# A change to a kernel

A Trainium2 kernel in raw Bass. Each change is traced through the code before it is run; then its result is given, and at the end why.

## The inputs

From the reference program:

~~~python
D_MODEL = 2048
BATCH = 1
SEQ = 256
DEPTH = 1
RET_HEADS = 4
RET_HEAD_DIM = 256
RET_WIDTH = RET_HEADS * RET_HEAD_DIM
RET_CHUNK = 128
RET_ROPE_THETA = 10000.0
MOBA_HEADS = 8
MOBA_HEAD_DIM = 128
MOBA_WIDTH = MOBA_HEADS * MOBA_HEAD_DIM
MOBA_BLOCK = 256
MOBA_TOPK = 3
MOBA_Q_CHUNK = 64
ROPE_THETA = 500000.0
ROT_DIM = MOBA_HEAD_DIM // 4
D_FF = 5632
CONV_WIDTH = 3
EPS = 1e-6
IN_SIZES = (RET_WIDTH, RET_WIDTH, RET_WIDTH, RET_WIDTH,
            MOBA_WIDTH, MOBA_WIDTH, MOBA_WIDTH,
            D_MODEL, D_MODEL)
IN_TOTAL = sum(IN_SIZES)
BRANCH_WIDTH = 1024
N_BRANCH = 3
A_HEADS = 8
A_KV_HEADS = 2
A_HEAD_DIM = 128
A_WIDTH = A_HEADS * A_HEAD_DIM
IDX_HEADS = 16
IDX_DIM = 64
TOPK_MAX = 256
IDX_SCALE = (IDX_DIM ** -0.5) * (IDX_HEADS ** -0.5)
A_SCALE = A_HEAD_DIM ** -0.5
B_HEADS = 8
B_Q_RANK = 512
B_KV_RANK = 256
B_NOPE = 128
B_ROPE = 64
B_QK_DIM = B_NOPE + B_ROPE
B_V = 128
B_WIDTH = B_HEADS * B_V
B_SCALE = B_QK_DIM ** -0.5
ROPE_THETA_2 = 10000.0
def setup_inputs(seed=0):
    out = dict(first_inputs(seed))
    for name, value in second_inputs(seed + 1).items():
        if name != "x":
            out[name + "_2"] = value
    return out
def setup_inputs(seed=0):
    import zlib
    import numpy as np
    out = dict(_drawn_inputs(seed))
    spreads = {}
    factors = {'ret_norm_w': 3.061,
     'conv_b': 6.304,
     'norm_g_2': 5.932,
     'mem_norm_g_2': 8.0,
     'a_q_norm_g_2': 8.0,
     'a_k_norm_g_2': 8.0,
     'b_q_lat_norm_g_2': 8.0,
     'b_kv_lat_norm_g_2': 8.0,
     'b_q_norm_g_2': 8.0,
     'b_k_norm_g_2': 8.0,
     'c_q_norm_g_2': 8.0,
     'c_k_norm_g_2': 8.0}
    for name, (base, spread) in spreads.items():
        noise = np.random.default_rng([zlib.crc32(name.encode()), seed]).standard_normal(out[name].shape)
        drawn = base * np.exp(spread * noise) if base else spread * noise
        out[name] = __import__('jax').numpy.asarray(drawn.astype(out[name].dtype))
    for name, factor in factors.items():
        out[name] = (out[name] * factor).astype(out[name].dtype)
    return out
~~~

## The kernel

This version passes the check below. Parts that the changes do not touch are left out, as marked.

~~~python
from contextlib import ExitStack
import concourse.bass as bass
import numpy as np
from concourse import mybir
F32 = mybir.dt.float32
F32R = mybir.dt.float32r
I32 = mybir.dt.int32
ALU = mybir.AluOpType
ACT = mybir.ActivationFunctionType
AX_X = mybir.AxisListType.X
ds = bass.ds
P = 128
D = 2048
S = 256
T = S // P
FF = 5632
CH = 512
GK = 2
# ... lines 19 to 24 left out
W = 1024
NCH = D // CH
GD = KT // GK
GW = W // P // GK
FB = FF // CH
FT = CH // P
# ... lines 31 to 33 left out
NBIAS = NCH * 3
POSN = 64 + S
PHASES = [
    ("moba_proj", 6 * GD, 6), ("ret_proj", 8 * GD, 8), ("merge_moba", NCH * (GD + GW), 2 * NCH),
    ("gates_ret", NCH * GD, NCH), ("up_ret", NCH * GW, NCH), ("out1", NCH * GD, NCH), ("mem0", GD, 1),
    ("ffn", (FB * 3 - 1) * GD, 0), ("mem1", GD, 1), ("ffn_down", GD, 0), ("mem2", 2 * GD, 2),
    ("c_proj", 4 * GD, 4), ("a_proj", 8 * GD, 8), ("b_proj", 3 * GD, 3),
    ("gates_b0", GD, 1), ("merge_c", NCH * (GD + GW), 2 * NCH), ("b_up", 3 * 2 + 4, 7), ("gates_b1", GD, 1),
    ("merge_a", NCH * (GD + GW), 2 * NCH), ("gates_b", 2 * GD, 2), ("up_b", NCH * GW, NCH), ("out2", NCH * GD, NCH)]
# ... lines 43 to 103 left out
        self.base, self.i, self.per = base, i, per
    def count(self, k=0):
        return self.base + k + self.i * self.per if self.per else self.base + k
# ... lines 107 to 113 left out
        self.wait, self.sem, self.total, self.k, self.i, self.per = wait, sem, 0, 0, 0, 0
# ... lines 115 to 119 left out
        self.total, self.k, self.i, self.per = self.total + self.k, 0, i, per
    def leave(self, n):
        assert self.k == self.per, (self.k, self.per)
        self.total, self.k, self.i, self.per = self.total + n * self.per, 0, 0, 0
def build(nc, x_in, mem_in, w_stream, params, final_w, pos_pack, constants, out):
    with ExitStack() as ctx:
# ... lines 126 to 138 left out
        X = sb("X", [P, T, D], F32, at_x)
        HT = sb("HT", [P, KT, 2, S], F32R, at_ht)
        PA = sb("PA", [P, T, 4096], F32, at_pa)
        PAC = sb("PAC", [P, 8, T, CH], F32, at_pa)
# ... lines 143 to 149 left out
        SGX = sb("SGX", [P, NCH * T * CH], F32, at_sgx)
# ... lines 151 to 166 left out
        SG = {"merge_moba": sb("SG_MOBA", [P, T, CH], F32, at_u2), "merge_c": sb("SG_C", [P, T, CH], F32, at_u2 + 12 * KB),
              "merge_a": sb("SG_A", [P, T, CH], F32, at_pa + 12 * KB)}
        TMP = sb("TMP", [P, T, CH], F32, at_pa + 16 * KB)
# ... lines 170 to 183 left out
        RAW = sb("RAW", [P, RING, GK, CH], F32, take(16 * KB))
        WH = sb("WH", [P, RING, GK, CH], F32R, take(16 * KB))
        WL = sb("WL", [P, RING, GK, CH], F32R, take(16 * KB))
# ... lines 187 to 203 left out
        def con(name, rows=P):
            o, n = CON[name]
            return CONST[0:rows, o:o + n]
# ... lines 207 to 209 left out
        def gate_chunk(col):
            return SGX[:, ds(col * T, T * CH)].rearrange("p (t n) -> p t n", t=T)
        ident = con("ident")
        IK, IW, KV_LAT, KPE = slice(0, 64), 64, slice(80, 336), slice(336, 400)
        PB_KV, PB_Z, PB_KPE = slice(512, 768), 768, slice(768 + W, 768 + W + 64)
        def rows(dram):
            return dram.rearrange("(t p) d -> p t d", p=P)
# ... lines 217 to 230 left out
        x_loaded = sem("x_loaded")
# ... lines 232 to 269 left out
        bias_stored = sem("bias_stored")
# ... lines 271 to 305 left out
        BIAS_AT = (2, 4, 7, 10, 12, 15)
# ... lines 307 to 312 left out
        def merged_tiles(p):
            c, r = p // GW - 1, p % GW
            return [4 * c + 2 * (r - 1), 4 * c + 2 * (r - 1) + 1] if r in (1, 2) and c >= 0 else []
        @block.sync
        def _(sp):
            for t in range(T):
                sp.dma_start(X[:, t], rows(x_in)[:, t]).then_inc(x_first[t], 16)
# ... lines 320 to 332 left out
        def _(pool):
            def hold(sem, value):
                pool.wait_ge(sem, value)
                pool.sem_inc(pool_held, 1)
# ... lines 337 to 465 left out
        def _(pe):
# ... lines 467 to 527 left out
            def head_scores(br, H):
                pe.wait_ge(qkt_ready, H.count(1))
                last = len(br["d"]) - 1
                if br is RET:
                    for s, cols in enumerate((slice(0, S), slice(S, CAUS))):
                        for c in range(2):
                            ins = pe.matmul(PS[:, 6, cols], QKT[:, 1, c, s * P:(s + 1) * P], QKT[:, 0, c, s * P:S],
                                            start=c == 0, stop=c == last)
                    ins.then_inc(scores, 1)
                    pe.sem_inc(pt_done, 1)
# ... lines 538 to 570 left out
            pe.sem_inc(qk_tr, 1)
            pe.sem_inc(idx_tr, 1)
            pe.sem_inc(bias_done, 2)
# ... lines 574 to 587 left out
            product_loop("merge_moba", NCH, [(GD, HT), (GW, U[1])], ret_step)
            def bias_step(i, p):
                if p not in BIAS_AT:
                    return
                k = At(BIAS_AT.index(p), i, len(BIAS_AT))
# ... lines 593 to 602 left out
            pe.wait_ge(bias_copied, NBIAS + 1)
            def up_steps(name, chunks_before):
                def steps(p):
                    if merged_tiles(p):
                        pe.wait_ge(merged_ready, chunks_before + p // GW)
                        transposes(name, MERGED[name], merged_tiles(p))
                return steps
            def out_steps(name, chunks_before):
                def steps(p):
                    if p in (1, 2):
                        pe.wait_ge(merged_ready, chunks_before + NCH)
                        transposes(name, MERGED[name], merged_tiles(NCH * GW + p))
# ... lines 615 to 618 left out
            straight("up_ret", NCH, GW, U[0], up_steps("merged1", 0))
# ... lines 620 to 699 left out
            def index_step(_, p):
# ... lines 701 to 710 left out
                elif p % 2 == 0 and p // 2 <= PAIRS:
# ... lines 712 to 714 left out
                    for j in range(2):
                        q = slice(64 * j, 64 * j + 64)
# ... lines 717 to 732 left out
            product_loop("merge_c", 2, [(GD, HT), (GW, U[0])] * 2, a_step)
# ... lines 734 to 745 left out
            product_loop("merge_a", NCH, [(GD, HT), (GW, U[1])], b_step)
            products("gates_b", [(GD, HT)] * 2, 0)
            pe.wait_ge(head_out, HEADS + 1)
            straight("up_b", NCH, GW, U[2], up_steps("merged2", NCH))
# ... lines 750 to 752 left out
        def _(act):
# ... lines 754 to 764 left out
            def evacuations(name, g, i, p, per_iter, dst, func=ACT.Copy):
                if p % GD == GD - 1:
# ... lines 767 to 770 left out
                    act.activation(dst(i * (per_iter * CH) + c * CH if n.per else c * CH), PS[:, pair:pair + 2, :],
# ... lines 772 to 777 left out
                        split(g, p + RING)
                        evacuations(name, g, i, p, 2, dst, func)
                        if steps:
                            steps(i, p)
                ch.leave(iters - first)
            def mean_squares(pairs, scale, done, junk=None):
                for n, (src, acc) in enumerate(pairs):
                    o = junk if junk is not None else PS[:, 4:8, :].rearrange("p b n -> p (b n)")
                    ins = act.activation(o, src, ACT.Square, scale=scale, accum_out=acc)
                    if n + 1 < len(pairs):
                        link(ins)
                ins.then_inc(done, 1)
            def transposed(name, dst, ks, gain):
                for k in ks:
                    at = TR[name] + k
                    act.wait_ge(tr_done, at + 1)
                    act.activation(dst[:, k, 0, :], PS[:, 4 + at % 4, 0:S], ACT.Copy,
                                   scale=par(gain, k) if gain else 1.0).then_inc(tr_hi, 1)
            def head_transpose(br, H, gains, parts=2):
                act.wait_ge(qk_tr, H.count(2))
                for a in range(parts):
                    whole = len(set(br["d"])) == 1 and not gains
                    for c, n in enumerate([P] if whole else br["d"]):
                        w = S * len(br["d"]) if whole else S
                        dst = QKT[:, a].rearrange("p c s -> p (c s)")[0:n, c * S:c * S + w]
                        ins = act.activation(dst, PS[0:n, 4 + a, c * S:c * S + w], ACT.Copy,
                                             scale=par(gains[a], c) if gains and c < PAR[gains[a]][1] else 1.0)
                ins.then_inc(qkt_ready, 1)
            def head_exp(br, H, M):
                act.wait_ge(maxima, M.count(1))
                cut = P if br["causal"] else S
                end = CAUS if br["causal"] else 2 * S
                act.activation(PR[:, 0:cut], SC[:, 0:cut], ACT.Exp, bias=NM[:, 0:1], accum_out=RS[:, 0:1])
                act.activation(PR[:, cut:end], SC[:, cut:end], ACT.Exp, bias=NM[:, 1:2], accum_out=RS[:, 1:2]).then_inc(probs, 1)
            def head_probs(br, H):
                act.wait_ge(pt_done, H.count(1))
                n = CAUS if br["causal"] else 512
                act.activation(PT[:, 0:n], PS[:, 7, 0:n], ACT.Copy).then_inc(pt_ready, 1)
            def head_output(br, H, h):
                act.wait_ge(ot_done, H.count(1))
                nd = br["dv"] // P
                for c in range(nd):
                    dst = U[br["u"]][:, ds(h * nd + c, 1), 0, :]
                    ins = act.activation(dst, PS[:, 5:6, c * S:(c + 1) * S], ACT.Copy,
                                         scale=par("ret", h * nd + c) if br is RET else 1.0)
                ins.then_inc(ot_hi, 1)
            def head_squares(br, N):
                act.wait_ge(qk_raw, N.count(1))
                d = sum(br["d"])
                mean_squares([(QK[:, a, t, 0:d], MS[:, 2 * a + t:2 * a + t + 1]) for a in range(2) for t in range(T)],
                             float(d) ** -0.5, qk_ms, JK[:, 0:d])
            def head_steps(br, H, M, h, gains=None, at=(0, 1, 3, 6), parts=2):
                return dict(zip(at, (lambda: head_transpose(br, H, gains, parts), lambda: head_exp(br, H, M),
                                     lambda: head_probs(br, H), lambda: head_output(br, H, h))))
            act.dma_start(CONST[:, 0:NFIRST], constants[:, 0:NFIRST]).then_inc(con_loaded, 16)
# ... lines 833 to 838 stand in the diff
                ins = act.activation(PS[:, 4 * t:4 * t + 4, :].rearrange("p b n -> p (b n)"), X[:, t, :], ACT.Square,
                                     scale=D ** -0.5, accum_out=MS[:, t:t + 1])
            ins.then_inc(norm_ms, 1)
            act.dma_start(CONST[:, NFIRST:NCON], constants[:, NFIRST:NCON]).then_inc(tables_loaded, 16)
            act.dma_start(POSI[:], pos_pack[:, POSN:POSN + 2]).then_inc(pos_loaded, 16)
            act.dma_start(DECAY[:].rearrange("p h n -> p (h n)"), constants[:, NCON:]).then_inc(decay_loaded, 16)
            act.wait_ge(par_loaded, 16)
            split(At(0), 0)
            transposed("h1", HT, pairs_ahead(0), "attn")
            for j in range(1, RING):
                split(At(0), j)
            g = At(GROUP0["moba_proj"])
            for p in range(2 * GD):
                if 0 < p < GD:
                    transposed("h1", HT, pairs_ahead(p), "attn")
                split(g, p + RING)
                evacuations("moba_proj", g, 0, p, 2, lambda c: MQKV[:, :, ds(c, CH)])
            act.activation(REL[:, 0, :], par("rel", 0, 32), ACT.Copy).then_inc(rel_hi, 1)
            act.wait_ge(ang_ready, 1)
            act.wait_ge(tables_loaded, 16)
            for a in range(2):
                act.activation(ROPE[:, 1, a], ANG[:, 0], ACT.Sin)
                ins = act.activation(ROPE[:, 0, a], ANG[:, 1], ACT.Sin, scale=-1.0, bias=con("hpi"))
            ins.then_inc(rope_ready, 1)
            project("moba_proj", 3, lambda c: MQKV[:, :, ds(c, CH)], first=1)
            def moba_step(i, p):
                for r in range(2):
                    st = head_steps(MOBA, At(MOBA0 + r, i, 2), At(r, i, 2), i * 2 + r, None, (2, 3, 5, 7))
                    if p - 8 * r in st:
                        st[p - 8 * r]()
            project("ret_proj", 4, lambda c: PA[:, :, ds(c, CH)], moba_step)
            act.wait_ge(prod_free, 2 + PROD0["merge_moba"])
            act.activation(PA[:, :, 3 * W:4 * W], PA[:, :, 3 * W:4 * W], ACT.Silu).then_inc(gate_ready, 1)
            def merge(name, iters, chunks, links=0, steps=None):
                per = chunks * (GD + GW)
                with act.Fori(0, iters) as i:
                    ch.enter(i, links)
                    g = At(GROUP0[name], i, per)
                    for p in range(per):
                        split(g, p + RING)
                        if steps:
                            steps(i, p)
                        b, r = p // (GD + GW), p % (GD + GW)
                        if r == GD - 1:
                            n = At(PROD0[name] + 2 * b, i, 2 * chunks)
                            act.wait_ge(group_used, g.count(p + 1))
                            act.wait_ge(prod_free, n.count(2))
                            pair = 2 * (n.base % 2)
                            act.activation(SG[name][:], PS[:, pair:pair + 2, :], ACT.Sigmoid).then_inc(prod_free, 1)
                ch.leave(iters)
            def ret_step(i, p):
                H = At(RET0, i, 1)
                if p == 4:
                    head_transpose(RET, H, None)
                elif p == 7:
                    act.wait_ge(pv_done, H.count(1))
                    mean_squares([(PS[:, 4, t * 256:(t + 1) * 256], MS[:, t:t + 1]) for t in range(T)], 1 / 16.0, o_ms, JK[:])
                elif p == 10:
                    head_output(RET, H, i)
            act.wait_ge(head_out, RET0 + 1)
            act.dma_start(POSB[:], pos_pack[:, 0:POSN]).then_inc(pos_loaded, 16)
            merge("merge_moba", NCH, 1, 1, ret_step)
            def bias_step(i, p):
                if p not in BIAS_AT:
                    return
# ... lines 904 to 922 stand in the diff
                    for t in range(T):
                        ins = act.activation(JUNK[:, t, :], MEMR[:, t, :], ACT.Square, scale=D ** -0.5, accum_out=MS[:, t:t + 1])
                    ins.then_inc(norm_ms, 1)
            def chunk_squares(c):
                act.wait_ge(prod_free, 2 + PROD0["out1"] + c + 1)
                if c == 0:
                    act.wait_ge(norm_ms, 2)
                for t in range(T):
                    ins = act.activation(JUNK[:, t, c * CH:(c + 1) * CH], X[:, t, c * CH:(c + 1) * CH], ACT.Square,
                                         scale=D ** -0.5, accum_out=MSC[:, t, c:c + 1])
                return ins
            for p in range(NCH * GD):
                split(At(GROUP0["out1"]), p + RING)
                if p in (1, 2):
                    transposed("merged1", HT, merged_tiles(NCH * GW + p), None)
                if p == 3:
                    act.dma_start(FINALW[:], final_w.partition_broadcast(P)).then_inc(fw_loaded, 16)
                if 4 <= p < 4 + KT:
                    transposed("mem", MEMT, [p - 4], "mem")
                if p % GD == 1 and p > GD:
                    chunk_squares(p // GD - 1)
            for p in range(GD):
                g = At(GROUP0["mem0"])
                evacuations("mem0", g, 0, p, 1, lambda c: CKV[:, :, c:c + CH])
                split(g, p + RING)
                if p == 0:
                    chunk_squares(NCH - 1).then_inc(x_sq, 1)
                if p >= 4:
                    transposed("h2", HT, [2 * p - 8, 2 * p - 7], "ffn")
            def up_copy(u, end, f, tile):
                act.wait_ge(group_used, end)
                if tile.per or tile.base >= FT:
                    act.wait_ge(ffn_sum, tile.count(1 - FT))
                act.activation(FC[:, f, :], PS[:, 4 * (u.base % 2) + f, 0:S], ACT.Copy).then_inc(ffn_copied, 1)
            def silu(tile, f, blk):
                act.wait_ge(ffn_conv, tile.count(1))
                act.activation(FA[:, f, :], FY[:, f % 2, :], ACT.Silu).then_inc(ffn_silu, 1)
            def block_hi(blk, end):
                act.wait_ge(ffn_prod, blk.count(1))
                if end is not None:
                    act.wait_ge(group_used, end)
                act.activation(ACTT[:, :, 0, :], FP[:], ACT.Copy).then_inc(ffn_hi, 1)
            g0 = GROUP0["ffn"]
            for p in range(2 * GD):
                if p < 4:
                    transposed("h2", HT, [8 + 2 * p, 9 + 2 * p], "ffn")
                split(At(g0), p + RING)
                if p == 7:
                    for f in range(FT):
                        up_copy(At(0), g0 + GD, f, At(f))
                if 9 <= p <= 12:
                    silu(At(p - 9), p - 9, None)
            for f in range(FT):
                up_copy(At(1), g0 + 2 * GD, f, At(FT + f))
            with act.Fori(0, FB - 1) as b:
                g = At(g0 + 2 * GD, b, 3 * GD)
                for p in range(3 * GD):
                    split(g, p + RING)
                    if p == 4:
                        block_hi(At(0, b, 1), g.count())
                    if p in (7, 15):
                        for f in range(FT):
                            up_copy(At(2 + p // 8, b, 4), g.count(p + 1), f, At(8 + p // 8 * FT + f, b, 8))
                    if 9 <= p <= 12:
                        silu(At(8 + p - 9, b, 8), p - 9, None)
            for p in range(GD):
                g = At(GROUP0["mem1"])
                split(g, p + RING)
                if p == FT:
                    block_hi(At(FB - 1), g.count())
                evacuations("mem1", g, 0, p, 1, lambda c: CKV[:, :, CH + c:CH + c + CH])
            for p in range(GD):
                split(At(GROUP0["ffn_down"]), p + RING)
            for p in range(2 * GD):
                g = At(GROUP0["mem2"])
                split(g, p + RING)
                if p == 0:
                    act.wait_ge(x_done, 1)
                    mean_squares([(X[:, t, :], MS[:, t:t + 1]) for t in range(T)], D ** -0.5, norm_ms)
                if p in (4, 5):
                    act.wait_ge(x_done, p - 2)
                    ins = act.activation(PS[:, 4:8, :].rearrange("p b n -> p (b n)"), X[:, p - 4, :], ACT.Square,
                                         scale=D ** -0.5, accum_out=MST[:, 0, 0, p - 4:p - 3])
                    if p == 4:
                        link(ins)
                    else:
                        ins.then_inc(norm_ms, 1)
                if p >= 8 and p % 2 == 0:
                    cols = slice((p // 2 - 4) * CH, (p // 2 - 3) * CH)
                    act.dma_start(rows(x_scratch)[:, :, cols], X[:, :, cols]).then_inc(x_stored, 16)
                transposed("h3", HT, h3_tiles(p), "norm2")
                evacuations("mem2", g, 0, p, 2, lambda c: CKV[:, :, 2 * CH + c:3 * CH + c])
            act.wait_ge(x_stored, 16 * NCH)
            project("c_proj", 2, lambda c: PB[:, :, ds(c, CH)])
            act.wait_ge(prod_free, 2 + PROD0["a_proj"])
            act.activation(PB[:, :, W:2 * W], PB[:, :, W:2 * W], ACT.Silu).then_inc(gate_ready, 1)
            def c_step(i, p):
                if p == 0:
                    head_squares(CMEM, At(0, i, 1))
                st = head_steps(CMEM, At(C0, i, 1), At(8, i, 1), i, ("cq", "ck"), (4, 6, 9, 14))
                if p in st:
                    st[p]()
            with act.Fori(0, 4) as i:
                ch.enter(i, 3)
                g = At(GROUP0["a_proj"], i, 2 * GD)
                for p in range(2 * GD):
                    split(g, p + RING)
                    if p % GD == GD - 1:
                        c = p // GD
                        dst = PAC[:, ds(i * 2 + c, 1)].rearrange("p a t n -> p (a t) n")
                        evacuate(At(PROD0["a_proj"] + c, i, 2), g.count(p + 1), dst)
# ... lines 1034 to 1040 stand in the diff
            squares = [(PAC[:, h // 4, t, h % 4 * P:(h % 4 + 1) * P], MST[:, 0, t, h:h + 1]) for h in range(8) for t in range(T)]
            squares += [(PAC[:, 2, t, h * P:(h + 1) * P], MST[:, 1, t, h:h + 1]) for h in range(2) for t in range(T)]
            def index_step(p):
                if p == 0:
                    act.wait_ge(idx_tr, 2)
                    act.activation(QKT[:, 1, 0, :], PS[:, 5, 0:S], ACT.Copy).then_inc(idx_ready, 1)
                elif p % 2 and p // 2 < PAIRS:
                    act.wait_ge(idx_tr, p // 2 + 3)
                    act.activation(QKT[:, 0, 0, :], PS[:, 4, 0:S], ACT.Copy).then_inc(idx_ready, 1)
                elif p % 2 == 0 and p // 2 <= PAIRS:
                    k = p // 2 - 1
                    act.wait_ge(idx_dots, k + 1)
                    act.wait_ge(idx_sum, k + 1)
                    act.activation(SC[:, 0:CAUS], PS[:, 6, 0:CAUS], ACT.Relu)
                    act.activation(PR[:, 0:CAUS], PS[:, 7, 0:CAUS], ACT.Relu).then_inc(idx_relu, 1)
                elif p == TOPK_AT:
                    act.activation(PAC[:, 3:5], PAC[:, 3:5], ACT.Silu).then_inc(gate_ready, 1)
                elif p > TOPK_AT:
                    for src, acc in squares[4 * (p - TOPK_AT - 1):4 * (p - TOPK_AT)]:
                        link(act.activation(JK[:, 0:P], src, ACT.Square, scale=P ** -0.5, accum_out=acc))
            act.wait_ge(prod_free, 2 + PROD0["b_proj"])
            for p in range(3 * GD):
                g = At(GROUP0["b_proj"])
                split(g, p + RING)
                evacuations("b_proj", g, 0, p, 3, lambda c: PB[:, :, c + (PB_Z - CH if c else 0):c + (PB_Z if c else CH)])
                index_step(p)
            act.sem_inc(a_ms, 1)
            def gates_b(name, chunk, count, steps=None):
                for p in range(count * GD):
                    split(At(GROUP0[name]), p + RING)
                    evacuations(name, At(GROUP0[name]), 0, p, count, lambda c: gate_chunk(chunk * CH + c), ACT.Sigmoid)
                    if steps:
                        steps(p)
            def latent_squares(p):
                if p == 0:
                    act.wait_ge(prod_free, 2 + PROD0["gates_b0"])
                    for t in range(T):
                        act.activation(PS[:, 4 + 2 * t, :], PB[:, t, 0:512], ACT.Square, scale=512 ** -0.5, accum_out=MS[:, t:t + 1])
                        act.activation(PS[:, 5 + 2 * t, 0:256], PAC[:, 7, t, KV_LAT], ACT.Square, scale=1 / 16.0,
                                       accum_out=MS[:, 2 + t:3 + t])
                        ins = act.activation(PS[:, 5 + 2 * t, 256:320], PAC[:, 7, t, KPE], ACT.Square, scale=192 ** -0.5,
                                             accum_out=MS[:, 4 + t:5 + t])
                    ins.then_inc(lat_ms, 1)
                elif p == 2:
                    act.activation(PB[:, :, PB_Z:PB_Z + W], PB[:, :, PB_Z:PB_Z + W], ACT.Silu).then_inc(gate_ready, 1)
                elif 4 <= p < 7:
                    transposed("lat", LATT, [2 * p - 8, 2 * p - 7], "lat")
            gates_b("gates_b0", 0, 1, latent_squares)
            def a_step(i, p):
                r = p // 6
                st = head_steps(ASP, At(A0 + r, i, 4), At(12 + r, i, 4), i * 4 + r, ("aq", "ak"), (0, 1, 3, 5), 1 if r else 2)
                if p - 6 * r in st:
                    st[p - 6 * r]()
            merge("merge_c", 2, 2, 0, a_step)
            g0, n0 = GROUP0["b_up"], PROD0["b_up"]
            scale = 192 ** -0.5
            def square_q(c):
                act.wait_ge(prod_free, 2 + n0 + c + 1)
                cols = slice(c * CH, (c + 1) * CH)
                return act.activation(SQQ[:, :, cols], QB[:, :, cols], ACT.Square, scale=scale)
            def square_k(c):
                act.wait_ge(prod_free, 2 + n0 + 3 + c + 1)
                src = KVB[:, :, c * CH:(c + 1) * CH].rearrange("p t (h d) -> p t h d", h=2)[:, :, :, 0:P]
                return act.activation(SQK[:, :, 2 * c:2 * c + 2, :], src, ACT.Square, scale=scale)
            for p in range(10):
                split(At(g0), p + RING)
                if p == 0:
                    act.wait_ge(head_out, A0 + 8 + 1)
                    act.wait_ge(prod_free, 2 + n0)
                if p < 6 and p % 2:
                    evacuate(At(n0 + p // 2), g0 + p + 1, QB[:, :, p // 2 * CH:(p // 2 + 1) * CH])
                if p in (2, 4):
                    square_q(p // 2 - 1)
                if p >= 6:
                    evacuate(At(n0 + 3 + p - 6), g0 + p + 1, KVB[:, :, (p - 6) * CH:(p - 5) * CH])
                if p == 6:
                    square_q(2).then_inc(bq_sq, 1)
                if p > 6:
                    square_k(p - 7)
            square_k(3).then_inc(bk_sq, 1)
            gates_b("gates_b1", 1, 1)
            def b_step(i, p):
                r = p // 6
                st = head_steps(BLA, At(B0 + r, i, 2), At(20 + r, i, 2), i * 2 + r, ("bqn", "bkn"), (0, 1, 3, 5))
                if p - 6 * r in st:
                    st[p - 6 * r]()
            merge("merge_a", NCH, 1, 0, b_step)
            act.wait_ge(head_out, HEADS + 1)
            act.dma_start(X[:], rows(x_scratch)).then_inc(x_back, 16)
            gates_b("gates_b", 2, 2)
            for p in range(NCH * GW):
                split(At(GROUP0["up_b"]), p + RING)
                transposed("merged2", HT, merged_tiles(p), None)
            for p in range(NCH * GD):
                if p + RING < NCH * GD:
                    split(At(GROUP0["out2"]), p + RING)
                if p in (1, 2):
                    transposed("merged2", HT, merged_tiles(NCH * GW + p), None)
                if p % GD == GD - 1:
                    c = p // GD
# ... lines 1141 to 1147 stand in the diff
            link = ch.link
            def split(g, j):
                dve.wait_ge(hi_split, g.count(j + 1))
                s = g.slot(j)
                dve.tensor_tensor(WL[:, s], RAW[:, s], WH[:, s].bitcast(F32), ALU.subtract).then_inc(lo_split, 1)
            def stream(name, iters, per, steps=None, first=0):
                with dve.Fori(first, iters) as i:
                    for p in range(per):
                        split(At(GROUP0[name], i, per), p + RING)
                        if steps:
                            steps(i, p)
            def scaled_rows(dst, src, t, gain=None, cols=slice(0, D), inv=MS):
                if gain is None:
                    return dve.tensor_scalar(dst[:, t, cols], src[:, t, cols], inv[:, t:t + 1], None, ALU.mult)
                return dve.scalar_tensor_tensor(out=dst[:, t, cols], in0=src[:, t, cols], scalar=MS[:, t:t + 1],
                                                in1=gain, op0=ALU.mult, op1=ALU.mult)
            def rows_by_halves(n):
                dve.wait_ge(norm_rstd, n)
                for cols in (slice(0, D // 2), slice(D // 2, D)):
                    for t in range(T):
                        ins = scaled_rows(ROWS, X, t, cols=cols)
                    ins.then_inc(norm_rows, 1)
            def transposed(name, dst, ks, gain):
                for k in ks:
                    at = TR[name] + k
                    dve.wait_ge(tr_hi, at + 1)
                    hi, ps = dst[:, k, 0, :].bitcast(F32), PS[:, 4 + at % 4, 0:S]
                    if gain:
                        ins = dve.scalar_tensor_tensor(out=dst[:, k, 1, :], in0=ps, scalar=par(gain, k), in1=hi,
                                                       op0=ALU.mult, op1=ALU.subtract)
                    else:
                        ins = dve.tensor_tensor(dst[:, k, 1, :], ps, hi, ALU.subtract)
                    ins.then_inc(tr_lo, 1)
            def head_scores(br, H, M, h):
                dve.wait_ge(scores, H.count(1))
                if br is RET:
                    dve.tensor_tensor(PT[:, 0:CAUS], PS[:, 6, 0:CAUS], DECAY[:, ds(h, 1), :].rearrange("p a n -> p (a n)"),
                                      ALU.mult).then_inc(pt_ready, 1)
                    dve.sem_inc(probs, 1)
                    return
                if br["causal"]:
                    mask = BIAS[:, ds(h, 1), :].rearrange("p a n -> p (a n)") if br is ASP else con("mask")
                    link(dve.scalar_tensor_tensor(out=SC[:, 0:CAUS], in0=PS[:, 6, 0:CAUS], scalar=br["scale"], in1=mask,
                                                  op0=ALU.mult, op1=ALU.add))
                    cut, end = P, CAUS
                else:
                    link(dve.tensor_scalar(SC[:], PS[:, 6, :], br["scale"], None, ALU.mult))
                    cut, end = S, 2 * S
                dve.tensor_reduce(NM[:, 0:1], SC[:, 0:cut], AX_X, ALU.max, negate=True)
                dve.tensor_reduce(NM[:, 1:2], SC[:, cut:end], AX_X, ALU.max, negate=True).then_inc(maxima, 1)
            def head_values(br, H, gate):
                dv = br["dv"]
                if br is RET:
                    dve.wait_ge(o_rstd, At(H.base - RET0, H.i, H.per).count(1))
                    inv = MS
# ... lines 1203 to 1231 left out
            for s, n in ((head_out, 1), (dist_used, 1), (idx_sum, 1), (ffn_free, 2)):
                dve.sem_inc(s, n)
# ... lines 1234 to 1273 left out
            def merge(name, iters, chunks, merged, links=0, steps=None):
                add = name == "merge_a"
                per = chunks * (GD + GW)
                with dve.Fori(0, iters) as i:
                    ch.enter(i, links)
                    g = At(GROUP0[name], i, per)
                    for p in range(per):
# ... lines 1281 to 1283 left out
                        b, r = p // (GD + GW), p % (GD + GW)
                        if r == GD + GW - 1:
                            n = At(PROD0[name] + 2 * b + 1, i, 2 * chunks)
                            dve.wait_ge(prod_free, n.count(2))
                            dve.wait_ge(group_used, g.count(p + 1))
                            ps = PS[:, 2 * (n.base % 2):2 * (n.base % 2) + 2, :]
                            m = merged[:, :, ds(i * (chunks * CH) + b * CH, CH)]
                            dve.tensor_tensor(TMP[:] if add else m, ps, SG[name][:], ALU.mult).then_inc(prod_free, 1)
                            if add:
                                dve.wait_ge(prod_free, n.count(3))
                                dve.tensor_tensor(m, m, TMP[:], ALU.add)
                ch.leave(iters)
            def ret_step(i, p):
                st = head_steps(RET, At(RET0, i, 1), None, i, lambda t: PA[:, t, ds(i * 256 + 3 * W, 256)], (5, 8, 10))
                if p in st:
                    st[p]()
            merge("merge_moba", NCH, 1, MERGED["merged1"], 0, ret_step)
            def bias_step(i, p):
                if p + 2 not in BIAS_AT:
                    return
                k = At(BIAS_AT.index(p + 2), i, len(BIAS_AT))
                dve.wait_ge(dist_ready, k.count(1))
                dve.wait_ge(bias_done, k.count(1))
                hot = OH[:, k.base % 2]
                link(dve.tensor_scalar(hot, DI[:], con("lo"), None, ALU.is_ge))
                dve.scalar_tensor_tensor(out=hot, in0=DI[:], scalar=con("hi"), in1=hot.bitcast(F32), op0=ALU.is_lt,
                                         op1=ALU.mult).then_inc(onehot, 1)
                dve.wait_ge(onehot, k.count(1))
                dve.sem_inc(dist_used, 1)
            with dve.Fori(0, 2) as i:
                ch.enter(i, len(BIAS_AT))
                for p in range(2 * GD):
                    split(At(GROUP0["gates_ret"], i, 2 * GD), p + RING)
                    bias_step(i, p)
            ch.leave(2)
            def up_chunk(name, merged, c):
                n, end = PROD0[name] + c, GROUP0[name] + (c + 1) * GW
                cols = slice(c * CH, (c + 1) * CH)
                dve.wait_ge(group_used, end)
                ps = PS[:, 2 * (n % 2):2 * (n % 2) + 2, :]
                gated = gate_chunk(c * CH)
                dve.tensor_tensor(gated, ps, gated, ALU.mult).then_inc(prod_free, 1)
                dve.wait_ge(prod_free, 2 + n + 1)
                dve.tensor_tensor(merged[:, :, cols], merged[:, :, cols], gated, ALU.add).then_inc(merged_ready, 1)
            dve.wait_ge(prod_free, 2 + PROD0["up_ret"])
            for p in range(NCH * GW):
                split(At(GROUP0["up_ret"]), p + RING)
                transposed("merged1", HT, merged_tiles(p), None)
                if p % GW == GW - 1:
                    up_chunk("up_ret", MERGED["merged1"], p // GW)
                if p in (8, 12):
                    dve.wait_ge(norm_rstd, 2)
                    ins = scaled_rows(MEMR, MEMR, p // 4 - 2)
                    if p == 12:
                        ins.then_inc(norm_rows, 1)
            def residual(name, p):
                c = p // GD
                n = PROD0[name] + c
# ... lines 1342 to 1348 stand in the diff
                    transposed("merged1", HT, merged_tiles(NCH * GW + p), None)
                if 4 <= p < 4 + KT:
                    transposed("mem", MEMT, [p - 4], "mem")
                if p % GD == GD - 1:
                    residual("out1", p).then_inc(prod_free, 1)
            for p in range(GD):
                split(At(GROUP0["mem0"]), p + RING)
                if p == 1:
                    dve.wait_ge(x_sq, 1)
                    dve.tensor_reduce(MS[:, 0:T], MSC[:], AX_X, ALU.add).then_inc(norm_ms, 1)
                    link(dve.memset(FU[:, :, 0:2], 0.0))
                if p == 2:
                    rows_by_halves(3)
                if p >= 4:
                    transposed("h2", HT, [2 * p - 8, 2 * p - 7], "ffn")
            def up_sums(u, tile):
                for f in range(FT):
                    dve.wait_ge(ffn_copied, tile.count(f + 1))
                    dve.tensor_tensor(FU[:, f, 2:S + 2], PS[:, 4 * (u.base % 2) + f, S:2 * S], FC[:, f, :], ALU.add).then_inc(ffn_sum, 1)
                dve.wait_ge(ffn_sum, tile.count(FT))
                dve.sem_inc(ffn_free, 1)
            def conv(f, tile, feature, silu_done):
                z, y = FU[:, f, :], FY[:, f % 2, :]
                if silu_done is not None:
                    dve.wait_ge(ffn_silu, silu_done)
                link(dve.tensor_scalar(y, z[:, 2:S + 2], par("conv", feature * 4 + 2), par("conv", feature * 4 + 3),
                                       ALU.mult, ALU.add))
                link(dve.scalar_tensor_tensor(out=y, in0=z[:, 1:S + 1], scalar=par("conv", feature * 4 + 1), in1=y,
                                              op0=ALU.mult, op1=ALU.add))
                dve.scalar_tensor_tensor(out=y, in0=z[:, 0:S], scalar=par("conv", feature * 4), in1=y,
                                         op0=ALU.mult, op1=ALU.add).then_inc(ffn_conv, 1)
            def b_tile(f, tile, feature, silu_done):
                conv(f, tile, feature, silu_done)
                dve.wait_ge(ffn_conv, tile.count(1))
                ins = dve.tensor_tensor(FP[:, f, :], FA[:, f, :], FY[:, f % 2, :], ALU.mult)
                if f == FT - 1:
                    ins.then_inc(ffn_prod, 1)
            def block_lo(blk):
                dve.wait_ge(ffn_hi, blk.count(1))
                dve.tensor_tensor(ACTT[:, :, 1, :], FP[:], ACTT[:, :, 0, :].bitcast(F32), ALU.subtract).then_inc(ffn_lo, 1)
            def down_add(u, end):
                dve.wait_ge(group_used, end)
                half, c0 = 4 * (u.base % 2), 2 * (u.base % 2)
                for c in range(2):
                    o = X[:, :, (c0 + c) * CH:(c0 + c + 1) * CH]
                    ins = dve.tensor_tensor(o, PS[:, half + 2 * c:half + 2 * c + 2, :], o, ALU.add)
                ins.then_inc(ffn_free, 1)
            g0 = GROUP0["ffn"]
            for p in range(2 * GD):
                if p < 4:
                    transposed("h2", HT, [8 + 2 * p, 9 + 2 * p], "ffn")
                split(At(g0), p + RING)
                if p == 7:
                    up_sums(At(0), At(0))
                if 8 <= p <= 11:
# ... lines 1404 to 1438 left out
            dve.sem_inc(x_done, 1)
            dve.wait_ge(fw_loaded, 16)
            for p in range(2 * GD):
                split(At(GROUP0["mem2"]), p + RING)
                if p in (1, 2):
                    dve.wait_ge(norm_rstd, 4)
                    scaled_rows(X, X, p - 1, FINALW[:]).then_inc(x_done, 1)
                if p in (7, 8):
                    dve.wait_ge(norm_rstd, 5)
                    scaled_rows(ROWS, X, p - 7, inv=MST[:, 0, 0]).then_inc(norm_rows, 1)
# ... lines 1449 to 1461 left out
            halves = [(0, slice(0, P)), (1, slice(P, CAUS))]
            def topk_round(r):
# ... lines 1464 to 1467 left out
                for t, cols in halves:
                    ins = dve.max(M8[:, t, :], src[:, cols])
                link(ins)
                for t, cols in halves:
                    ins = dve.match_replace(left[:, cols], M8[:, t, :], src[:, cols], TAKEN)
# ... lines 1473 to 1475 left out
            for p in range(3 * GD):
                split(At(GROUP0["b_proj"]), p + RING)
                if p % 2 and 3 <= p < TOPK_AT:
                    k = (p - 3) // 2
                    dve.wait_ge(idx_relu, k + 2)
                    for j, src in enumerate((SC, PR)):
                        for t, cols in halves:
                            w = PAC[:, 7, t, IW + 2 * k + j:IW + 2 * k + j + 1]
                            ins = dve.scalar_tensor_tensor(out=PT[:, cols], in0=src[:, cols], scalar=w, in1=PT[:, cols],
                                                           op0=ALU.mult, op1=ALU.add)
                        link(ins)
                    dve.sem_inc(idx_sum, 1)
# ... lines 1488 to 1541 left out
            for p in range(NCH * GW):
                split(At(GROUP0["up_b"]), p + RING)
                transposed("merged2", HT, merged_tiles(p), None)
                if p % GW == GW - 1:
                    up_chunk("up_b", MERGED["merged2"], p // GW)
            dve.wait_ge(x_back, 16)
            for p in range(NCH * GD):
                if p + RING < NCH * GD:
                    split(At(GROUP0["out2"]), p + RING)
                if p in (1, 2):
                    transposed("merged2", HT, merged_tiles(NCH * GW + p), None)
                if p % GD == GD - 1:
                    link(residual("out2", p))
                    dve.sem_inc(prod_free, 1)
                    dve.sem_inc(out_ready, 1)
def groups_of(w):
    k, n = w.shape
    return w.reshape(k // (GK * P), GK, P, n // CH, CH).transpose(3, 0, 2, 1, 4).reshape(n // CH, -1, P, GK * CH)
def lay_out(x):
    w_in, w_in2 = x["w_in"][0], x["w_in_2"][0]
    stream = np.empty((GROUPS, P, GK * CH), np.float32)
# ... lines 1563 to 1580 left out
    for b in range(FB + 1):
# ... lines 1582 to 1586 left out
        if b:
            put(groups_of(down[(b - 1) * CH:b * CH]))
# ... lines 1589 to 1631 left out
    for g in range(4):
        rows = slice(32 * g, 32 * g + 32)
        ints[rows, 0:32] = pos[32 * g:32 * g + 32]
        ints[rows, 32:64] = pos[P + 32 * g:P + 32 * g + 32]
# ... lines 1636 to 1638 left out
def kernel(**inputs):
# ... lines 1640 to 1643 left out
    arrays = {"x_in": x["x"].reshape(S, D), "mem_in": x["mem_2"].reshape(S, D), "w_stream": stream, "params": pack,
# ... lines 1645 to 1652 left out
~~~

## The check

Each version is built for the chip and then run in the instruction-level simulator with its race detector on. The run must end, and the outputs must be finite and agree with the reference within bounds. A version can fail by a data race, a semaphore race, a deadlock, NaN or inf, wrong values, a read of memory that it has not written, or a refusal by the build. The simulator fills memory that was never written with NaN and refuses most reads of bytes that still belong to an earlier tile.

## Change 1, to the kernel above

~~~diff
--- before.py
+++ after.py
@@ -833,6 +833,7 @@
             act.dma_start(PARAM[:], params).then_inc(par_loaded, 16)
             act.sem_inc(prod_free, 2)
             act.sem_inc(bias_copied, 1)
+            act.sem_inc(bias_stored, 16)
             act.sem_inc(idx_relu, 1)
             for t in range(T):
                 act.wait_ge(x_first[t], 16)
@@ -904,19 +905,20 @@
                 s = BIAS_AT.index(p)
                 k = At(s, i, len(BIAS_AT))
                 act.wait_ge(bias_done, k.count(3))
-                if s:
-                    act.wait_ge(bias_stored, k.count() * 16)
+                act.wait_ge(bias_stored, k.count(1) * 16)
                 act.activation(BE[:].rearrange("p (b q) s -> p b (q s)", b=2), PS[0:32, 4:6, :], ACT.Copy).then_inc(bias_copied, 1)
                 act.wait_ge(bias_copied, k.count(2))
                 act.dma_start(bias_scratch[:, s % 3, ds(i * 16 + s // 3 * 8, 8), :], BE[:]).then_inc(bias_stored, 16)
-                if s == len(BIAS_AT) - 1:
-                    act.wait_ge(bias_stored, k.count(1) * 16)
             act.wait_ge(head_out, RET0 + 4 + 1)
             act.dma_start(MEMR[:], rows(mem_in)).then_inc(mem_loaded, 16)
             project("gates_ret", 2, gate_chunk, bias_step, func=ACT.Sigmoid)
-            act.dma_start(X[:], rows(x_in)).then_inc(x_loaded, 16)
             for p in range(NCH * GW):
                 split(At(GROUP0["up_ret"]), p + RING)
+                if p == 1:
+                    act.wait_ge(bias_stored, 16 * (NBIAS + 1))
+                if p % GW == 1:
+                    cols = slice(p // GW * CH, (p // GW + 1) * CH)
+                    act.dma_start(X[:, :, cols], rows(x_in)[:, :, cols]).then_inc(x_loaded, 16)
                 transposed("merged1", HT, merged_tiles(p), None)
                 if p == 3:
                     act.wait_ge(mem_loaded, 16)
@@ -1034,7 +1036,7 @@
                     c_step(i, p)
             ch.leave(4)
             act.wait_ge(head_out, C0 + 4 + 1)
-            act.wait_ge(bias_stored, 16 * NBIAS)
+            act.wait_ge(bias_stored, 16 * (NBIAS + 1))
             for g in range(4):
                 act.dma_start(BIAS[32 * g:32 * g + 32, :, :].rearrange("p h (s k) -> p h s k", s=3),
                               bias_scratch[8 * g:8 * g + 8].rearrange("h s p k -> p h s k")).then_inc(bias_loaded, 16)
@@ -1141,7 +1143,7 @@
                     act.wait_ge(out_ready, c + 1)
                     act.dma_start(rows(out)[:, :, c * CH:(c + 1) * CH], X[:, :, c * CH:(c + 1) * CH]).then_inc(out_stored, 16)
             act.wait_ge(out_stored, 16 * NCH)
-            act.wait_ge(bias_stored, 16 * NBIAS)
+            act.wait_ge(bias_stored, 16 * (NBIAS + 1))
         @block.vector
         def _(dve):
             ch = Chain(dve.wait_ge, dve_chain)
@@ -1342,7 +1344,7 @@
                 dve.wait_ge(group_used, GROUP0[name] + p + 1)
                 o = X[:, :, c * CH:(c + 1) * CH]
                 return dve.tensor_tensor(o, PS[:, 2 * (n % 2):2 * (n % 2) + 2, :], o, ALU.add)
-            dve.wait_ge(x_loaded, 16)
+            dve.wait_ge(x_loaded, 16 * NCH)
             for p in range(NCH * GD):
                 split(At(GROUP0["out1"]), p + RING)
                 if p in (1, 2):
~~~

### Trace

**1. The diff, hunk by hunk.**
- Hunk 1: ACT adds `act.sem_inc(bias_stored, 16)` in its preamble, beside the `sem_inc` of `prod_free`, `bias_copied` and `idx_relu`.
- Hunk 2a: in `bias_step`, the wait `if s: ... k.count() * 16` becomes an unconditional `k.count(1) * 16`. The wait after the store at `s == 5` is removed.
- Hunk 2b: the one DMA of all `X` before the `up_ret` loop goes. In its place stand four column DMAs inside that loop, with a `bias_stored` wait at p == 1. Semaphore `x_loaded`.
- Hunk 3: the wait before the `BIAS` loads rises to 16 * (NBIAS + 1).
- Hunk 4: the last ACT wait on `bias_stored` rises likewise.
- Hunk 5: DVE waits for `x_loaded` 16 * NCH instead of 16.

**2. The `bias_stored` counts.** `count(k)` returns `self.base + k + self.i * self.per`. With `k = At(s, i, 6)` the wait is 16 * (s + 1 + 6i).
- i = 0, s = 0: wait 16. The preamble has given 16, and no DMA has been issued, so it is met.
- i = 0, s = 1: wait 32. The value is 16 plus one store, 32.
- i = 0, s = 5: wait 96 = 16 + 5 * 16.
- i = 1, s = 0: wait 112 = 16 + 6 * 16. This trip had no wait of its own before, because the removed one covered it.
- i = 1, s = 5: wait 192 = 16 + 11 * 16.

The final total is 16 + 12 * 16 = 208. NBIAS is NCH * 3 = 12 with NCH = 2048 / 512 = 4, and two trips of six stores make 12. So 16 * 13 = 208 in hunks 3 and 4 agrees with the total.

**3. Can a wait be met by the wrong increments?** The Trainium skill's page on DMA warns that two DMAs in flight on one semaphore can fill a count between them. Here each store k is issued only after the wait for 16 * (k + 1), which is everything issued until then, so at most one store is in flight. The preamble's 16 comes from the same ACT stream, ahead of the first wait. No threshold can be met by a mix of partial increments.

That same page also says a DMA semaphore must be 0 at its first DMA use, and this one stands at 16. Does that break anything here? Increments add, the value is a multiple of 16, and every wait includes the offset. On the printed arithmetic nothing goes wrong; whether the builder refuses an engine increment on a DMA's semaphore is not shown. This stays as a residual doubt.

**4. Reuse of `BE`.** The copy `act.activation(BE[:]..., PS[0:32, 4:6, :], ACT.Copy)` overwrites `BE`, which store k-1 reads. The wait directly before it requires store k-1 complete, at every k, including k = 6 across the trip boundary. The store itself follows `act.wait_ge(bias_copied, k.count(2))`: k = 0 needs 2, from the preamble's 1 plus the copy. Unaltered and ordered.

**5. The removed last wait.** After k = 11 the store of `BE` can be in flight as the loop ends. Which instruction could overwrite `BE` before it lands? The removed wait stood ahead of the `X` load, which suggests that `BE` shares bytes with `X`; the allocation lines are left out. In the new order ACT does:
- p = 0: `split` writes `WH`, in its own allocation; `merged_tiles(0)` has c = -1 and returns an empty list.
- p = 1: `split`, then `act.wait_ge(bias_stored, 16 * (NBIAS + 1))`, 208, so store 11 has landed. Only then comes the first `X` DMA.
- p = 3: `JUNK` is written, after that wait too.

What of DVE meanwhile? In `up_ret` it writes `WL`, then at p = 3 `up_chunk` writes `SGX` and `merged1`, both already live while `BE` was in use. `MEMR` was loaded before `gates_ret`, so it was live beside `BE` as well. `HT` low parts follow `tr_hi`, which ACT gives no earlier than p = 5. Nothing printed lands on `BE` early.

**6. The split `X` load.** GW = 1024 / 128 / 2 = 4, and the loop runs p = 0..15. `p % GW == 1` holds at 1, 5, 9, 13, giving columns 0:512, 512:1024, 1024:1536, 1536:2048. That covers all 2048 once. Source and destination are both [128, 2, 512] with a contiguous last dim; the existing `x_stored` DMAs use the same slices in the other direction. ACT may issue plain DMAs.

Former users of `X`'s bytes: the whole load used to be issued earlier, at the end of `gates_ret`. Every new DMA is issued later on the same ACT stream, so each order that protected the old one still stands ahead of it, except the removed `bias_stored` wait, whose place the wait at p == 1 takes.

Does a later writer or reader meet the moved load? `JUNK` at p = 3 overlaps in time with chunk 0, but `chunk_squares` later writes `JUNK` while `X` must survive, so the two cannot share bytes. `MEMR` is read at the same step and outlives `X`'s load.

**7. The readers of `X`.** DVE's `dve.wait_ge(x_loaded, 16 * NCH)` is 64, the sum of the four DMAs. The full sum cannot be reached by a part, so completion order among the four is irrelevant. `residual("out1", p)` then reads and writes `X`. ACT's `chunk_squares(c)` waits `prod_free` 2 + n + 1, which DVE's residual raises after that wait, so all four chunks are in. Other waits on `x_loaded` or `bias_stored` in left-out lines cannot be seen.

**8. Deadlock.** DVE reaches the 64 wait after its own `up_ret` loop. ACT's p = 13 DMA needs `split(..., 17)` and earlier ones, and `tr_done` for merged tiles; these depend on DVE's `up_ret` steps, which precede its wait. ACT therefore reaches p = 13 without needing DVE's `out1`. The p = 1 wait depends only on stores already issued. No cycle appears.

**9. The `BIAS` loads.** They read `bias_scratch` after 208, hence after all twelve stores to DRAM. With the offset, an unchanged 192 would have been one store short; hunk 3 raises it. The end wait agrees.

**10. Weighing.** No fault was found in the printed code. The riskiest new access is the first `X` column DMA over bytes that the last `BE` store may still read; `act.wait_ge(bias_stored, 16 * (NBIAS + 1))` at p == 1 closes it. The remaining doubts are the engine increment on a DMA semaphore and waits in unseen lines. The forecast is that the version passes.

Verdict before the run: it passes the check (chance of passing: 87 in 100).

### Result

The version passed the check.

## Why change 1 passed

A near version failed with a data race:

~~~text
RaceCondition: Single-core race (core 0)
WRITE(X_49) without proper synchronization with prior op READ(BE_95) that updates bias_stored to 208, but this WRITE only waited on bias_stored >= 192. Both are SDMA packets (numbered per (queue, engine) ring, over the whole run, in the order their producers registered them): prior is packets on HWDGE queue of Activation (qActDynamicHW) engines 0,1,2,3,4,5,6,7,8,9,10,11,12,13,14,15 (#18 on engine 0); current is packets on HWDGE queue of Activation (qActDynamicHW) engines 0,1,2,3,4,5,6,7,8,9,10,11,12,13,14,15 (#19 on engine 0): the two DMAs spray these bytes over their engines differently (or t [cut]
[cut]
~~~

From that version to this one:

~~~diff
--- before.py
+++ after.py
@@ -913,7 +913,11 @@
             act.dma_start(MEMR[:], rows(mem_in)).then_inc(mem_loaded, 16)
             project("gates_ret", 2, gate_chunk, bias_step, func=ACT.Sigmoid)
-            act.dma_start(X[:], rows(x_in)).then_inc(x_loaded, 16)
             for p in range(NCH * GW):
                 split(At(GROUP0["up_ret"]), p + RING)
+                if p == 1:
+                    act.wait_ge(bias_stored, 16 * (NBIAS + 1))
+                if p % GW == 1:
+                    cols = slice(p // GW * CH, (p // GW + 1) * CH)
+                    act.dma_start(X[:, :, cols], rows(x_in)[:, :, cols]).then_inc(x_loaded, 16)
                 transposed("merged1", HT, merged_tiles(p), None)
                 if p == 3:
@@ -1341,5 +1345,5 @@
                 o = X[:, :, c * CH:(c + 1) * CH]
                 return dve.tensor_tensor(o, PS[:, 2 * (n % 2):2 * (n % 2) + 2, :], o, ALU.add)
-            dve.wait_ge(x_loaded, 16)
+            dve.wait_ge(x_loaded, 16 * NCH)
             for p in range(NCH * GD):
                 split(At(GROUP0["out1"]), p + RING)
~~~

The place that could most easily break is the overlap of `BE` and `X`. The last store of `bias_step` reads `BE` by DMA, and this change removes the wait that followed it at `s == len(BIAS_AT) - 1`. The allocation lines are left out, but the near version's message names the pair itself: a write of `X` against a read of `BE` whose completion takes `bias_stored` to 208.

In that version `act.dma_start(X[:], rows(x_in))` came straight after `project("gates_ret", ...)`. The last wait on `bias_stored` before it was the one at k = 11, 16 * 12 = 192, which covers only the preamble's 16 and eleven stores. The twelfth store could still be reading.

Here the load is split and moved into the `up_ret` loop, behind `act.wait_ge(bias_stored, 16 * (NBIAS + 1))` at p == 1. That is 16 * 13 = 208, the very value in the message. The first column DMA is issued after it at p = 1, the others at p = 5, 9 and 13 on the same stream. Both DMAs sit on one queue, but the message says that they spray these bytes over their engines differently, so the queue does not order the write after the read: the Trainium skill's DMA page says that nothing orders DMAs across engines and that the completion semaphore is the ordering a kernel author has. DVE's wait on 16 * NCH = 64 then needs all four loads before `residual` touches `X`.

The trace in hindsight. The forecast was right. Step 5 decided it: it asked what could overwrite `BE` after the removed wait, inferred the overlap with `X`, and followed the order to the 208 wait; the near run confirms that overlap. Steps 2 and 6 recount correctly: 208 after twelve stores, four loads of 512 columns. Step 5's overlap was a guess from the old wait's place, and its claim about other writers rested on left-out allocation lines; step 7 left unseen waits open. The pass settles, for the build and the simulator, step 3's doubt about an engine increment on a DMA's semaphore. What a chip does with `bias_stored` at 16 before its first DMA is not run; the DMA page asks for 0.

To carry over. When a wait after a loop's last DMA is removed, find the next write to bytes that may share that DMA's buffer and check that the wait before it counts every DMA, the preamble's increments included; issue order on one queue does not stand in for it where the two DMAs spread the bytes over their engines differently.
